# A change to a kernel

A Trainium2 kernel in raw Bass. Each change is traced through the code before it is run; then its result is given, and at the end why.

## The inputs

From the reference program:

~~~python
D_MODEL = 1024
BATCH = 1
SEQ = 512
DEPTH = 1
D_MIX = D_MODEL
D_GROUP = D_MIX // 4
HEAD_DIM = 64
N_HEADS = D_GROUP // HEAD_DIM
Q_BLOCK = 128
RWKV_LORA = 32
CONV_WIDTH = 4
LRU_C = 8.0
RMS_EPS = 1e-6
GN_EPS = 64e-5
N_RWKV_SHIFT = 3 * D_GROUP + 2 * RWKV_LORA
N_IN = 14 * D_GROUP + N_HEADS + 2 * RWKV_LORA
DEPTH_2 = 2
GRID_W = 64
CTX_LEN = 256
N_MIXERS = 4
GROUP_W = D_MODEL // N_MIXERS
MIX_W = N_MIXERS * GROUP_W
N_FOURIER = GROUP_W // HEAD_DIM
N_DIFF = GROUP_W // HEAD_DIM
DIFF_QK = HEAD_DIM // 2
DIFF_V = HEAD_DIM
N_NA = GROUP_W // HEAD_DIM
NA_KH_MAX = 8
NA_KW = 16
N_GMLP = GROUP_W // HEAD_DIM
CHUNK = 128
D_FF = 2816
CONV_W = 3
ROPE_BASE = 10000.0
EPS = 1e-6
IN_W = GROUP_W + 3 * GROUP_W + 3 * GROUP_W + 2 * GROUP_W
_drawn_inputs = setup_inputs
def setup_inputs(seed=0):
    out = dict(first_inputs(seed))
    for name, value in second_inputs(seed + 1).items():
        if name != "x":
            out[name + "_2"] = value
    return out
def setup_inputs(seed=0):
    import zlib
    import numpy as np
    out = dict(_drawn_inputs(seed))
    spreads = {}
    factors = {'rwkv_w2': 8.0,
     'rwkv_a0': 4.527,
     'rwkv_a2': 4.866,
     'rwkv_k_k': 4.205,
     'rwkv_k_a': 3.335,
     'rwkv_ln_g': 4.309,
     'rwkv_ln_b': 8.0,
     'lru_b_a': 8.0,
     'lru_b_x': 8.0,
     'g_mix_2': 8.0,
     'g_ffn_2': 6.663,
     'diff_qn_2': 8.0,
     'diff_kn_2': 8.0,
     'diff_lam_2': 8.0,
     'diff_subln_2': 64.0,
     'na_qn_2': 8.0,
     'na_kn_2': 8.0,
     'na_rpb_2': 64.0,
     'gmlp_norm_2': 8.0,
     'gmlp_b_2': 8.0,
     'ffn_conv_b_2': 7.089}
    for name, (base, spread) in spreads.items():
        noise = np.random.default_rng([zlib.crc32(name.encode()), seed]).standard_normal(out[name].shape)
        drawn = base * np.exp(spread * noise) if base else spread * noise
        out[name] = jnp.asarray(drawn.astype(out[name].dtype))
    for name, factor in factors.items():
        out[name] = (out[name] * factor).astype(out[name].dtype)
    return out
~~~

## The kernel

This version passes the check below. Parts that the changes do not touch are left out, as marked.

~~~python
from contextlib import ExitStack
import numpy as np
import concourse.bass as bass
from concourse import mybir
F32 = mybir.dt.float32
F32R = mybir.dt.float32r
ALU = mybir.AluOpType
ACT = mybir.ActivationFunctionType
AX = mybir.AxisListType.X
ds = bass.ds
P = 128
D = 1024
KD = D // P
S = 512
C = 256
NT = S // P
CT = C // P
MT = NT + CT
G = 256
H = 4
HD = 64
# ... lines 22 to 33 left out
FQ, FK, SQ, SK, RR, RK, RV, MISC, LX, GATE = 0, 2, 4, 6, 8, 10, 12, 14, 15, 17
# ... lines 35 to 38 left out
MOD_GROUPS = MOD_UNITS // 4
CONST, CONST_FIRST = {}, {}
# ... lines 41 to 67 left out
ROWS_FIRST = 2 * G
# ... lines 69 to 74 left out
        self.sem = ctx.enter_context(nc.semaphore(name))
        self.n = 0
        self.base = 0
    def up(self, instruction, by=1):
        instruction.then_inc(self.sem, by)
        self.n += by
        return self.n
# ... lines 82 to 88 left out
def meet(K):
    goal = K.met.n + 4
    @K.block.tensor
    def _(e):
        e.drain().then_inc(K.met.sem, 1)
        e.wait_ge(K.met.sem, goal)
    @K.block.vector
    def _(e):
        e.drain().then_inc(K.met.sem, 1)
        e.wait_ge(K.met.sem, goal)
    @K.block.scalar
    def _(e):
        e.drain().then_inc(K.met.sem, 1)
        e.wait_ge(K.met.sem, goal)
    @K.block.gpsimd
    def _(e):
        e.drain().then_inc(K.met.sem, 1)
        e.wait_ge(K.met.sem, goal)
    K.met.n = goal
    start_phase(K)
def arena(K, ctx, name, shape, dtype=F32):
    K.serial += 1
    return ctx.enter_context(K.nc.sbuf_tensor(f"{name}_{K.serial}", shape, dtype))
# ... lines 112 to 118 left out
def const(K, name, rows=slice(0, P)):
    if name in CONST:
        a, b = CONST[name]
        return K.cst[rows, a:b]
    a, b = CONST_FIRST[name]
    return K.cst_first[rows, a:b]
def prm(K, name, col=0, n=1, rows=slice(0, P)):
    a = PRM[name][0] + col
    return K.prm[rows, a:a + n]
def row(K, name, first=0, n=G):
    a = ROW[name][0] + first
    return K.rows_first[:, a:a + n] if a < ROWS_FIRST else K.rows[:, a - ROWS_FIRST:a - ROWS_FIRST + n]
def stream_weights(K, n_units):
    @K.block.sync
    def _(sp):
        for j in range(RING):
            sp.dma_start(K.ring[:, j], K.w_units[j]).then_inc(K.slot_full[j].sem, 16)
        with sp.Fori(0, n_units // RING - 1) as i:
            for j in range(RING):
                sp.wait_ge(K.unit_used.sem, i * RING + j + 1)
                sp.dma_start(K.ring[:, j], K.w_units[ds(i * RING + (j + RING), 1)]
                             .rearrange("u p n -> (u p) n")).then_inc(K.slot_full[j].sem, 16)
        for u in range(n_units - n_units % RING, n_units):
            sp.wait_ge(K.unit_used.sem, u - RING + 1)
            sp.dma_start(K.ring[:, u % RING], K.w_units[u]).then_inc(K.slot_full[u % RING].sem, 16)
def rms_phase(K, src, dst, parts, room=None):
# ... lines 145 to 147 left out
    with ExitStack() as ctx:
# ... lines 149 to 151 left out
        def _(act):
            exp_and_log(act)
            for n, (c0, w, _, shift) in enumerate(parts):
# ... lines 155 to 159 left out
                link(act, K.act_step, act.activation(rstd[:, c0:c0 + w], K.ps[n][:, 0:w], ACT.Ln,
                                                     bias=K.eps[:, 0:1], scale=1.0 / D))
# ... lines 162 to 170 left out
        def _(pe):
            for n, (c0, w, _, _) in enumerate(parts):
                for k in range(KD):
                    pe.wait_ge(square.sem, square.base + n * KD + k + 1)
                    mm = pe.matmul(K.ps[n][:, 0:w], const(K, "ones"), sq[:, k, 0:w],
                                   start=(k == 0), stop=(k == KD - 1))
                stat.up(mm)
# ... lines 178 to 197 left out
    def _(act):
        for k in range(KD):
            high_ready.up(act.copy(dst[0][:, k, 0:w], src[:, k, 0:w]))
    @K.block.vector
    def _(dve):
        for k in range(KD):
            dve.wait_ge(high_ready.sem, high_ready.base + k + 1)
            dve.tensor_tensor(dst[1][:, k, 0:w], src[:, k, 0:w], dst[0][:, k, 0:w].bitcast(F32), ALU.subtract)
    meet(K)
def split_high(K, act, i, j, guard=True):
# ... lines 208 to 251 left out
    def _(dve):
        def empty(i, j):
            dve.wait_ge(K.unit_done.sem, i * RING + (j + K.unit_done.base + 1))
            evac_main(dve, i * RING + j, K.ps[j]).then_inc(main_free.sem, 1)
        def unit(i, j):
            split_low(K, dve, i, j + 1)
            empty(i, j)
        dve.sem_inc(main_free.sem, RING)
        split_low(K, dve, 0, 0)
        in_turns(dve, count - 1, unit)
        empty(*divmod(count - 1, RING))
# ... lines 263 to 273 left out
        split_high(K, act, 0, 0, guard=False)
# ... lines 275 to 284 left out
def project_tokens(K, buf, tiles, moving):
    tile_done = K.signals["tile_done"]
# ... lines 287 to 303 left out
    def _(dve):
        for j in range(units):
            split_low(K, dve, 0, j)
        for m in range(min(NT, tiles)):
            dve.wait_ge(tile_done.sem, tile_done.base + m + 1)
            dve.tensor_copy(buf[:, m, :], K.ps[m][:, :])
    @K.block.scalar
    def _(act):
        for j in range(units):
            split_high(K, act, 0, j, guard=j > 0)
        for m in range(NT, tiles):
            act.wait_ge(tile_done.sem, tile_done.base + m + 1)
            act.copy(buf[:, m, :], K.ps[m][:, :])
# ... lines 317 to 319 left out
    meet(K)
def softmax_attention(K, items, scale, neg_lam=None, beside=None):
    n_comp = len(items[0]["scores"])
    scored, max_ready, exped, weighted, turned_up, turned_out, mixed, put = (K.signals[n] for n in (
        "scored", "max_ready", "exped", "weighted", "turned_up", "turned_out", "mixed", "put"))
    n_items = len(items)
    kmax = max(i["kw"] for i in items)
    biased = items[0]["bias"] is not None
# ... lines 328 to 330 left out
    with ExitStack() as ctx:
# ... lines 332 to 341 left out
        def _(pe):
            def scores(t):
                for c in range(n_comp):
# ... lines 345 to 347 left out
                    for group in items[t]["scores"][c]:
# ... lines 349 to 353 left out
            def turn(t):
# ... lines 355 to 360 left out
                for b in range(items[t]["kw"] // P):
                    mm = pe.transpose(K.psum[:, 4 * S + b * P:4 * S + b * P + P],
                                      probs[:, t % 2, 0, b * P:b * P + P], const(K, "ident"))
                turned_up.up(mm)
            def mix(t):
# ... lines 366 to 368 left out
                tiles = items[t]["tiles"]
                for b, tile in enumerate(tiles):
                    mm = pe.matmul(K.ps[out_bank + t % 2][:, 0:HD], turned[:, t % 2, b * P:b * P + P],
                                   items[t]["v"](tile), start=(b == 0), stop=(b == len(tiles) - 1))
                mixed.up(mm)
            for t in range(n_items + 2):
                if t < n_items:
                    scores(t)
                if beside:
                    beside(pe)
# ... lines 379 to 383 left out
        def _(dve):
            def maxima(t):
                kw, bias = items[t]["kw"], items[t]["bias"]
                for c in range(n_comp):
                    dve.wait_ge(scored.sem, scored.base + t * n_comp + c + 1)
                    m = neg_max[:, t, c:c + 1]
                    if bias is None:
# ... lines 391 to 395 left out
                    ins = dve.scalar_tensor_tensor(logits[:, t % 2, 0:S], score_tile(t, c, 0, S), scale, bias,
# ... lines 397 to 402 left out
            def combine(t):
                kw = items[t]["kw"]
# ... lines 405 to 410 left out
            def copy_turned(t):
# ... lines 412 to 414 left out
                w = min(items[t]["kw"], S)
                turned_out.up(dve.tensor_copy(turned[:, t % 2, 0:w], K.psum[:, 4 * S:4 * S + w]))
            def output(t):
                dve.wait_ge(mixed.sem, mixed.base + t + 1)
                src = K.ps[out_bank + t % 2][:, 0:HD]
                if n_comp == 1:
                    link(dve, K.dve_step, dve.reciprocal(inv[:, t, :], row_sum[:, t, :]))
                    put.up(dve.tensor_scalar(items[t]["out"], src, inv[:, t, 0:1], None, ALU.mult))
                else:
                    put.up(dve.tensor_copy(items[t]["out"], src))
# ... lines 425 to 434 left out
        def _(act):
            def exponentials(t):
                kw, bias = items[t]["kw"], items[t]["bias"]
                if t >= 2:
                    act.wait_ge(turned_up.sem, turned_up.base + t - 1)
                for c in range(n_comp):
                    act.wait_ge(max_ready.sem, max_ready.base + t * n_comp + c + 1)
                    src = logits[:, t % 2, 0:kw] if bias is not None else score_tile(t, c, 0, kw)
                    exped.up(act.activation(probs[:, t % 2, c, 0:kw], src, ACT.Exp, bias=neg_max[:, t, c:c + 1],
                                            scale=1.0 if bias is not None else scale,
# ... lines 445 to 456 left out
        meet(K)
def to_feature_major(K, y, tiles, put):
    turned_up, put_done = K.signals["turned_up"], K.signals["put"]
    @K.block.tensor
    def _(pe):
        for u in range(2):
            for n, m in enumerate(tiles):
                mm = pe.transpose(K.ps[u][:, n * P:n * P + P], y[:, m, u * P:u * P + P], const(K, "ident"))
            turned_up.up(mm)
    @K.block.vector
    def _(dve):
        for u in range(2):
            dve.wait_ge(turned_up.sem, turned_up.base + u + 1)
            put_done.up(put(dve, u, K.ps[u][:, 0:len(tiles) * P]))
    meet(K)
def forgetting_attention(K, p, v, y):
    gates, = (K.signals[n] for n in ("prepared",))
    rows = slice(64, 64 + H)
    with ExitStack() as ctx:
# ... lines 476 to 479 left out
        def _(dve):
            dve.memset(cum[:, :], 0.0)
            link(dve, K.dve_step, dve.tensor_scalar(x[rows, :], p[rows, MISC, PAD:PAD + S],
                                                    prm(K, "b_f", rows=rows), None, ALU.add))
            gates.up(dve.tensor_scalar(a[rows, :], x[rows, :], -1.0, None, ALU.mult))
            dve.wait_ge(K.signals["soft"].sem, K.signals["soft"].base + 1)
            link(dve, K.dve_step, dve.tensor_scalar(x[rows, :], x[rows, :], 0.0, -1.0, ALU.min, ALU.mult))
            link(dve, K.dve_step, dve.tensor_tensor(x[rows, :], x[rows, :], a[rows, :], ALU.add))
            link(dve, K.dve_step, dve.tensor_tensor_scan(cum[rows, :], const(K, "keep_all", rows), x[rows, :], 0.0,
                                                         ALU.mult, ALU.add))
        @K.block.scalar
        def _(act):
            exp_and_log(act)
            act.wait_ge(gates.sem, gates.base + 1)
            for func, scale, bias in ((ACT.Abs, 1.0, 0.0), (ACT.Exp, -1.0, 0.0)):
                link(act, K.act_step, act.activation(a[rows, :], a[rows, :], func, scale=scale))
            K.signals["soft"].up(act.activation(a[rows, :], a[rows, :], ACT.Ln, bias=K.one[rows, 0:1]))
        meet(K)
        items = []
        for h in range(H):
            i, r = h // 2, slice(64 * (h % 2), 64 * (h % 2) + HD)
            for t in range(NT):
                kw = (t + 1) * P
                q = p[r, FQ + i, PAD + t * P:PAD + t * P + P]
                items.append(dict(
                    scores=[[[(q, p[r, FK + i, PAD:PAD + kw], 0, kw),
                              (const(K, "head_row")[:, h * P:h * P + P], cum[:, 0:kw], 0, kw),
# ... lines 507 to 513 stand in the diff
    with ExitStack() as ctx:
        z = arena(K, ctx, "stick_z", [P, 2, S])
        e = arena(K, ctx, "stick_e", [P, 2, S])
        sp = arena(K, ctx, "stick_softplus", [P, 2, NT, S])
        w = arena(K, ctx, "stick_weights", [P, 2, NT, S])
        steps = [(h, t) for h in range(H) for t in reversed(range(NT))]
        @K.block.tensor
        def _(pe):
# ... lines 522 to 529 left out
            def sums(n):
# ... lines 531 to 535 left out
                pe.matmul(bank[:, t * P:S], const(K, "tri_ge"), sp[:, h % 2, t, t * P:S],
                          start=True, stop=False, skip_group_check=True)
                for j in range(t + 1, NT):
                    pe.matmul(bank[:, j * P:S], const(K, "ones"), sp[:, h % 2, j, j * P:S],
                              start=False, stop=False, skip_group_check=True)
                summed.up(pe.matmul(bank[:, t * P:t * P + P], const(K, "ident"), const(K, "stick_big"),
# ... lines 542 to 545 left out
                    pe.wait_ge(put.sem, put.base + h - 1)
                bank = K.ps[4 + h % 2]
                for m in range(NT):
                    for t in range(m + 1):
                        mm = pe.matmul(bank[:, m * HD:m * HD + HD], w[:, h % 2, t, m * P:m * P + P],
                                       v[:, t, h * HD:h * HD + HD], start=(t == 0), stop=(t == m))
                mixed.up(mm)
# ... lines 553 to 559 stand in the diff
                    mix(n // NT - 1)
            mix(H - 1)
        @K.block.scalar
        def _(act):
            def soft(n):
                h, t = steps[n]
                src = K.ps[n % 2][:, t * P:S]
# ... lines 567 to 570 left out
                act.activation(z[:, n % 2, t * P:S], src, ACT.Identity, scale=HD ** -0.5)
                link(act, K.act_step, act.activation(e[:, n % 2, t * P:S], src, ACT.Abs, scale=HD ** -0.5))
                link(act, K.act_step, act.activation(e[:, n % 2, t * P:S], e[:, n % 2, t * P:S], ACT.Exp,
                                                     scale=-1.0))
                zed.up(act.activation(e[:, n % 2, t * P:S], e[:, n % 2, t * P:S], ACT.Ln, bias=K.one[:, 0:1]))
# ... lines 576 to 587 left out
        def _(dve):
            def soft(n):
# ... lines 590 to 597 left out
                softp.up(dve.tensor_tensor(part, part, const(K, "strict_t"), ALU.mult))
# ... lines 599 to 616 left out
            output(H - 1)
        meet(K)
def rg_lru(K, p, out):
    conv, gated, rate_ready, done = (K.signals[n] for n in ("prepared", "scored", "exped", "weighted"))
    with ExitStack() as ctx:
# ... lines 622 to 629 left out
        def _(pool):
            K.loaded_late.up(pool.dma_start(w[:, :, :], K.lru_w_dram.rearrange("p (a b) -> p a b", a=4)), 16)
        w_value = K.loaded_late.n
        @K.block.vector
        def _(dve):
            for i in range(2):
                x = lambda k: p[:, LX + i, PAD - 3 + k:PAD - 3 + k + S]
                cw = lambda k: prm(K, "conv_w", 2 * k + i)
                link(dve, K.dve_step, dve.tensor_scalar(xc[:, i], x(0), cw(0), prm(K, "conv_b", i),
# ... lines 639 to 643 left out
                conv.up(ins)
# ... lines 645 to 655 left out
        def _(pe):
            pe.wait_ge(K.loaded_late.sem, w_value)
            for i in range(2):
                pe.wait_ge(conv.sem, conv.base + i + 1)
                pe.matmul(K.ps[2 * i][:, :], w[:, i], xc[:, i], start=True, stop=True)
                gated.up(pe.matmul(K.ps[2 * i + 1][:, :], w[:, 2 + i], xc[:, i], start=True, stop=True))
        @K.block.scalar
        def _(act):
            t0, t1 = th[:, 0, 0:2], th[:, 0, 2:4]
            link(act, K.act_step, act.activation(t0, prm(K, "lam", 0, 2), ACT.Abs))
            link(act, K.act_step, act.activation(t0, t0, ACT.Exp, scale=-1.0))
            link(act, K.act_step, act.activation(t0, t0, ACT.Ln, bias=K.one[:, 0:1]))
            link(act, K.act_step, act.activation(t1, prm(K, "lam", 0, 2), ACT.Relu, scale=-1.0))
            link(act, K.act_step, act.activation(t1[:, 0:1], t1[:, 0:1], ACT.Identity, bias=t0[:, 0:1]))
            link(act, K.act_step, act.activation(t1[:, 1:2], t1[:, 1:2], ACT.Identity, bias=t0[:, 1:2]))
            link(act, K.act_step, act.activation(s8[:, :], t1, ACT.Identity, scale=-8.0))
            act.wait_ge(gated.sem, gated.base + 2)
            for i in range(2):
                act.activation(r[:, i], K.ps[2 * i][:, :], ACT.Sigmoid, bias=prm(K, "b_a", i))
                link(act, K.act_step, act.activation(g[:, i], K.ps[2 * i + 1][:, :], ACT.Sigmoid,
                                                     bias=prm(K, "b_x", i)))
# ... lines 677 to 684 left out
        meet(K)
def rwkv(K, p, y):
    sig = K.signals
    with ExitStack() as ctx:
# ... lines 689 to 698 left out
        inner = ctx.enter_context(ExitStack())
        shifted = arena(K, inner, "shifted", [P, S])
        low = arena(K, inner, "low_rank", [P, S])
        lora = arena(K, inner, "lora", [64, G])
# ... lines 703 to 705 left out
        def _(pool):
            K.loaded_late.up(pool.dma_start(lora[:, :], K.lora_dram), 16)
        lora_value = K.loaded_late.n
# ... lines 709 to 711 left out
        def _(dve):
            for n, u in enumerate((MISC, RR, RR + 1, RK, RK + 1, RV, RV + 1)):
                rows = slice(0, 64) if u == MISC else slice(0, P)
                if n:
                    dve.wait_ge(mixed.sem, mixed.base + n)
                cur, prev = p[rows, u, PAD:PAD + S], p[rows, u, PAD - 1:PAD - 1 + S]
                link(dve, K.dve_step, dve.tensor_tensor(shifted[rows, :], prev, cur, ALU.subtract))
                mixed.up(dve.scalar_tensor_tensor(cur, shifted[rows, :], prm(K, "mu", (n - 1) % 7, rows=rows), cur,
                                                  ALU.mult, ALU.add))
            dve.wait_ge(mixed.sem, mixed.base + 7)
            dve.tensor_scalar(one_less[:, :], prm(K, "k_a", 0, 2), -1.0, 1.0, ALU.mult, ALU.add)
            for i in range(2):
                ins = dve.tensor_scalar(kk[:, i], k[:, i], prm(K, "k_k", i), None, ALU.mult)
# ... lines 725 to 727 left out
            for i in range(2):
                ins = dve.tensor_tensor_scan(cl[:, i], const(K, "chunk_keep"), nd[:, i], 0.0, ALU.mult, ALU.add)
            link(dve, K.dve_step, ins)
            kk_out.up(dve.tensor_tensor(nd[:, :, :], cl[:, :, :], nd[:, :, :], ALU.subtract))
            for i in range(2):
                ins = dve.tensor_scalar(t0[:, i], rate[:, i], prm(K, "k_a", i), one_less[:, i:i + 1],
# ... lines 734 to 736 left out
            for i in range(2):
                dve.scalar_tensor_tensor(rkr[:, i], r[:, i], prm(K, "r_k", i), k[:, i], ALU.mult, ALU.mult)
# ... lines 739 to 751 left out
        def _(act):
# ... lines 753 to 756 left out
            for i in range(2):
                act.activation(nd[:, i], K.ps[i][:, :], ACT.Sigmoid, bias=prm(K, "w0", i))
                ins = act.activation(rate[:, i], K.ps[2 + i][:, :], ACT.Sigmoid, bias=prm(K, "a0", i))
# ... lines 760 to 770 left out
        def _(pe):
            pe.wait_ge(K.loaded_late.sem, lora_value)
# ... lines 773 to 790 left out
        def _(pe):
            for q, x in enumerate((kk, rate, k, v)):
                for i in range(2):
                    if q == 3:
                        pe.wait_ge(turned_out[i].sem, turned_out[i].base + 1)
                    for c in range(NT):
                        mm = pe.transpose(K.ps[(2 * q + i) % 6][:, c * P:c * P + P], x[:, i, c * P:c * P + P],
                                          const(K, "ident"))
                    turned_up.up(mm)
        @K.block.vector
        def _(dve):
            for n in range(0, 8, 2):
                dve.wait_ge(turned_up.sem, turned_up.base + n + 1)
                ins = dve.tensor_copy(tok[n // 2][:, :, 0:P], K.ps[n % 6][:, :].rearrange("p (c f) -> p c f", c=NT))
                turned_out[0].up(ins)
        @K.block.scalar
        def _(act):
            for n in range(1, 8, 2):
                act.wait_ge(turned_up.sem, turned_up.base + n + 1)
                turned_out[1].up(act.copy(tok[n // 2][:, :, P:2 * P],
                                          K.ps[n % 6][:, :].rearrange("p (c f) -> p c f", c=NT)))
        meet(K)
        rwkv_chunks(K, kk, rate, k, r, a_tok, b_tok, k_tok, v_tok, decay_end, rkr, p, y)
def rwkv_chunks(K, ad, bd, kd, rd, a_tok, b_tok, k_tok, v_tok, decay_end, rkr, p, y):
    sig = K.signals
    produced, taken, x_ready, x_used, m_up, m_out, t_up, t_out, w_up, w_out, u_up, u_out, y_up, y_out, s_out = (
# ... lines 817 to 820 left out
    with ExitStack() as ctx:
# ... lines 822 to 832 left out
        def _(pe):
            for c in range(NT):
                tc_ = slice(c * CH, c * CH + CH)
                if c:
                    pe.wait_ge(y_out.sem, y_out.base + c)
                    pe.wait_ge(s_out.sem, s_out.base + c + 1)
                else:
                    pe.wait_ge(s_out.sem, s_out.base + 1)
# ... lines 841 to 960 left out
        def _(act):
            for n in range(NT * (LEVELS - 1)):
                act.wait_ge(m_up.sem, m_up.base + n + 1)
                if n:
                    act.wait_ge(t_up.sem, t_up.base + n)
                m_out.up(act.copy(m_mat[:, :, :, :].rearrange("p e i t -> p (e i t)"), K.ps[6][:, :]))
# ... lines 967 to 992 left out
        def _(act):
            exp_and_log(act)
            act.wait_ge(centred.sem, centred.base + 1)
            squared.up(act.activation(sqh, yh, ACT.Square))
            act.wait_ge(centred.sem, centred.base + 2)
            link(act, K.act_step, act.activation(stats2[:, :], stats2[:, :], ACT.Ln, bias=K.gn_eps[:, 0:1],
                                                 scale=1.0 / HD))
            inv.up(act.activation(stats2[:, :], stats2[:, :], ACT.Exp, scale=-0.5))
        meet(K)
def modulation_units(K, pe, n):
    for _ in range(min(n, MOD_UNITS - K.units_modulated)):
# ... lines 1004 to 1013 left out
def finish_modulation(K):
    rows, per_layer = 2 * MOD_GROUPS, MOD_GROUPS // 2
    summed, copied, turned_up = (K.signals[n] for n in ("summed", "prepared", "turned_up"))
    with ExitStack() as ctx:
        by_row = arena(K, ctx, "mods_by_row", [P, S])
        @K.block.tensor
        def _(pe):
            modulation_units(K, pe, MOD_UNITS)
            summed.up(pe.drain())
            pe.wait_ge(copied.sem, copied.base + 1)
            for j in range(4):
                mm = pe.transpose(K.ps[0][:, j * rows:(j + 1) * rows], by_row[0:rows, j * P:j * P + P],
                                  const(K, "ident", slice(0, rows))[:, 0:rows])
            turned_up.up(mm)
        @K.block.vector
        def _(dve):
# ... lines 1030 to 1032 left out
            bias = prm(K, "b_ada", 0, 2 * 6 * KD)
# ... lines 1034 to 1046 left out
def modulated_norm(K, layer, which, with_ctx, h, room=None):
# ... lines 1048 to 1052 left out
def query_key_norms(K, layer, p, with_ctx_q, rope):
    jobs = []
    for u, name, block, width in ((DK, "dkn", "block32", 32), (NK, "nkn", "block64", 64),
                                  (DQ, "dqn", "block32", 32), (NQ, "nqn", "block64", 64)):
# ... lines 1057 to 1061 left out
    with ExitStack() as ctx:
# ... lines 1063 to 1066 left out
        def _(act):
# ... lines 1068 to 1072 left out
            def root(n):
# ... lines 1074 to 1077 left out
                link(act, K.act_step, act.activation(rs[:, n % 2, 0:w], K.ps[n % 2][:, 0:w], ACT.Ln,
                                                     bias=K.eps[:, 0:1], scale=1.0 / width))
# ... lines 1080 to 1087 left out
        def _(pe):
            for n, (u, _, block, _, c0, w) in enumerate(jobs):
                pe.wait_ge(squared.sem, squared.base + n + 1)
                if n >= 2:
                    pe.wait_ge(inv.sem, inv.base + n - 1)
                summed.up(pe.matmul(K.ps[n % 2][:, 0:w], const(K, block), sq[:, n % 2, 0:w],
                                    start=True, stop=True))
        @K.block.vector
        def _(dve):
            for n, (u, name, _, _, c0, w) in enumerate(jobs):
                dve.wait_ge(inv.sem, inv.base + n + 1)
                done.up(dve.scalar_tensor_tensor(p[:, u, c0:c0 + w], p[:, u, c0:c0 + w], prm(K, name, layer),
                                                 rs[:, n % 2, 0:w], ALU.mult, ALU.mult))
        meet(K)
        @K.block.tensor
        def _(pe):
            for n, u in enumerate((DK, DK + 1, DQ, DQ + 1)):
                summed.up(pe.matmul(K.ps[n][:, :], const(K, "rope_swap"), p[:, u, 0:S], start=True, stop=True))
        @K.block.vector
        def _(dve):
            for n, u in enumerate((DK, DK + 1, DQ, DQ + 1)):
                dve.wait_ge(summed.sem, summed.base + n + 1)
                dve.tensor_tensor(p[:, u, 0:S], p[:, u, 0:S], rope[:, 0], ALU.mult)
                link(dve, K.dve_step, dve.tensor_tensor(turned[:, n], K.ps[n][:, :], rope[:, 1], ALU.mult))
                dve.tensor_tensor(p[:, u, 0:S], p[:, u, 0:S], turned[:, n], ALU.add)
        meet(K)
def fourier(K, p, dft, parts):
    first_up, first_out, second_up, put = (K.signals[n] for n in ("scored", "exped", "mixed", "put"))
    jobs = [(i, c0, w) for c0, w in parts for i in range(2)]
    with ExitStack() as ctx:
# ... lines 1118 to 1146 left out
        src = lambda q, w: K.psum[:, q * S:q * S + w].rearrange("p (t f) -> p t f", f=2 * P) if w == S \
# ... lines 1148 to 1164 left out
        def _(dve):
            first(dve, 0, dve.tensor_copy)
        @K.block.scalar
        def _(act):
            first(act, 1, act.copy)
        meet(K)
def differential_attention(K, layer, p, v, y, tiles, key_tiles, key0):
    with ExitStack() as ctx:
# ... lines 1173 to 1177 left out
        def _(dve):
            link(dve, K.dve_step, dve.tensor_tensor(prod[:, :, :], l4[:, 0:4:2], l4[:, 1:4:2], ALU.mult))
            summed.up(dve.tensor_reduce(neg_lam[:, 0:2], prod[:, :, :], AX, ALU.add))
            dve.wait_ge(exped.sem, exped.base + 1)
            link(dve, K.dve_step, dve.tensor_tensor(neg_lam[:, 2:3], neg_lam[:, 1:2], neg_lam[:, 0:1], ALU.subtract))
            dve.tensor_scalar(neg_lam[:, 3:4], neg_lam[:, 2:3], -lambda_init(layer), None, ALU.add)
        @K.block.scalar
        def _(act):
            act.wait_ge(summed.sem, summed.base + 1)
            exped.up(act.activation(neg_lam[:, 0:2], neg_lam[:, 0:2], ACT.Exp))
        meet(K)
        kw = len(key_tiles) * P
        items = []
# ... lines 1191 to 1203 left out
def neighbourhood_attention(K, layer, p, v, y, tiles, key_tiles, key0, bias):
    kw = len(key_tiles) * P
    items = []
# ... lines 1207 to 1218 left out
def head_norm(K, src, gain, tiles, factor=1.0):
# ... lines 1220 to 1222 left out
    with ExitStack() as ctx:
# ... lines 1224 to 1227 left out
        def _(act):
            exp_and_log(act)
            squared.up(act.activation(sq[:, :, :], src[:, m, :], ACT.Square))
            act.wait_ge(summed.sem, summed.base + 1)
            link(act, K.act_step, act.activation(st[:, :, :], st[:, :, :], ACT.Ln, bias=K.eps[:, 0:1],
                                                 scale=1.0 / HD))
            inv.up(act.activation(st[:, :, :], st[:, :, :], ACT.Exp, scale=-0.5))
        @K.block.vector
        def _(dve):
# ... lines 1237 to 1239 left out
            for t in range(n):
                ins = dve.tensor_tensor(
                    src[:, tiles[0] + t, :].rearrange("p (h d) -> p h d", d=HD),
                    src[:, tiles[0] + t, :].rearrange("p (h d) -> p h d", d=HD),
                    st[:, t, :].unsqueeze(2).to_broadcast([P, H, HD]), ALU.mult)
            link(dve, K.dve_step, ins)
            for t in range(n):
                dve.scalar_tensor_tensor(src[:, tiles[0] + t, :], src[:, tiles[0] + t, :], factor, gain,
                                         ALU.mult, ALU.mult)
        meet(K)
def chunk_gmlp(K, layer, uv, y, tiles, ws):
    mixed, put = K.signals["mixed"], K.signals["put"]
    @K.block.tensor
    def _(pe):
        for n, m in enumerate(tiles):
            for h in range(H):
                mm = pe.matmul(K.ps[n][:, h * HD:h * HD + HD], ws[:, h], uv[:, m, G + h * HD:G + h * HD + HD],
                               start=True, stop=True)
            mixed.up(mm)
    @K.block.vector
    def _(dve):
        for n, m in enumerate(tiles):
            dve.wait_ge(mixed.sem, mixed.base + n + 1)
            for h in range(H):
                c = slice(h * HD, h * HD + HD)
                ins = dve.scalar_tensor_tensor(y[:, m, c], K.ps[n][:, c], prm(K, "gmlp_b", layer * H + h),
                                               uv[:, m, c], ALU.add, ALU.mult)
    meet(K)
def feed_forward(K, layer, with_ctx):
    W = S + C if with_ctx else S
    conv, gate_done, emptied = K.signals["conv"], K.signals["silu"], K.signals["main_free"]
# ... lines 1271 to 1276 left out
    with ExitStack() as ctx:
# ... lines 1278 to 1280 left out
        inner = ctx.enter_context(ExitStack())
        z = arena(K, inner, "z", [P, 4, ZW])
        t = arena(K, inner, "conv_out", [P, 4, S + C])
        @K.block.gpsimd
        def _(pool):
            pool.memset(z[:, :, :], 0.0)
        meet(K)
# ... lines 1288 to 1302 left out
        def _(act):
            def empty(i, j):
                act.wait_ge(K.unit_done.sem, i * RING + (j + K.unit_done.base + 1))
                act.wait_ge(conv.sem, i * RING + (j + conv.base + 1))
# ... lines 1307 to 1309 left out
                if j % 2:
                    act.wait_ge(conv.sem, i * RING + (j + conv.base + RING))
# ... lines 1312 to 1320 left out
        def _(dve):
            def convolve(i, j):
                tile = (j % 2) * KF + j // 2
                column = lambda c: K.prm[:, ds(i * 2 + (c + tile), 1)]
# ... lines 1325 to 1328 left out
                for tap in range(3):
                    if tap:
                        dve.wait_ge(K.conv_step.sem, i * STEPS + (K.conv_step.base + at + tap))
                    for s, (c0, w, z0) in enumerate(spans):
                        to, src = t[:, j, c0:c0 + w], z[:, j, z0 - 1 + tap:z0 - 1 + tap + w]
                        if tap == 0:
                            ins = dve.tensor_scalar(to, src, column(wc), column(bc), ALU.mult, ALU.add)
                        else:
                            ins = dve.scalar_tensor_tensor(to, src, column(wc + 44 * tap), to, ALU.mult, ALU.add)
                    ins.then_inc(conv.sem if tap == 2 else K.conv_step.sem, 1)
                if j % 2:
                    dve.wait_ge(conv.sem, i * RING + (j + conv.base + RING + 1))
# ... lines 1341 to 1347 left out
            dve.sem_inc(conv.sem, RING)
# ... lines 1349 to 1353 left out
        conv.n += RING + 2 * KF
# ... lines 1355 to 1359 left out
        meet(K)
        inner.close()
        if K.probe:
            K.probe(f"hid{layer}", hid[:, :, 0:S])
        put, ctx_put, high_ready, low_ready = (K.signals[n] for n in ("put", "ctx_put", "high_ready", "low_ready"))
# ... lines 1365 to 1441 left out
        for s in (K.unit_used, K.unit_done, K.high_split, high_ready, low_ready):
            s.n += KF
        K.unit += KF
        meet(K)
SIGNALS = ("met", "act_step", "dve_step", "conv_step", "unit_used", "loaded_late", "unit_done", "high_split",
           "high_ready", "low_ready", "square", "stat", "rstd", "normed", "main_free", "ctx_free",
# ... lines 1448 to 1454 stand in the diff
        K = Kit()
        K.nc, K.serial, K.unit = nc, 0, 0
        K.probe = probe
        K.signals = {n: Signal(nc, ctx, n) for n in SIGNALS}
        K.met, K.unit_used, K.loaded_late = (K.signals[n] for n in ("met", "unit_used", "loaded_late"))
        K.unit_done, K.high_split = K.signals["unit_done"], K.signals["high_split"]
        K.act_step, K.dve_step, K.conv_step = (K.signals[n] for n in ("act_step", "dve_step", "conv_step"))
        K.slot_full = [Signal(nc, ctx, f"slot_full{j}") for j in range(RING)]
        K.w_units, K.lru_w_dram, K.lora_dram = dram["w_units"], dram["lru_w"], dram["lora"]
        sb = lambda name, shape: ctx.enter_context(nc.sbuf_tensor(name, shape, F32))
        K.psum = ctx.enter_context(nc.psum_tensor("psum", [P, 8 * S], F32))
        K.ps = [K.psum[:, j * S:(j + 1) * S] for j in range(8)]
        K.ring = sb("ring", [P, RING, KD * P])
        K.xT = sb("xT", [P, KD, S + C])
        K.w_high, K.w_low = arena_pair(K, ctx, "unit", [P, 2, KD * P])
        K.cst = sb("constants", [P, width(CONST)])
        K.prm = sb("parameters", [P, NPRM])
        K.rows = sb("row_parameters", [P, NROW - ROWS_FIRST])
        K.mods = sb("mods", [P, 2, 6 * KD, 2])
        K.gains = sb("gains", [P, 2, 2, 2, KD])
        scal = sb("scalars", [P, 8])
        K.eps, K.gn_eps, K.one, K.half, K.minus_half = (scal[:, j:j + 1] for j in range(5))
        first = ctx.enter_context(ExitStack())
        K.cst_first = arena(K, first, "constants_first", [P, width(CONST_FIRST)])
# ... lines 1479 to 1493 stand in the diff
            for at, value in ((K.eps, EPS), (K.gn_eps, GN_EPS), (K.one, 1.0), (K.half, HALF),
                              (K.minus_half, -HALF)):
                pool.memset(at, value)
            pool.memset(K.cond[:, :, :], 0.0)
        stream_weights(K, N_UNITS)
        @K.block.tensor
        def _(pe):
            pe.sem_inc(K.unit_done.sem, 1)
        K.unit_done.n = 1
        meet(K)
        first_block(K)
        first.close()
        second_block(K, dram)
        @K.block.sync
        def _(sp):
            sp.wait_ge(K.met.sem, K.met.n)
            sp.dma_start(dram["out"], K.xT[:, :, 0:S]).then_inc(K.signals["stored"].sem, 16)
            sp.wait_ge(K.signals["stored"].sem, 16)
def first_block(K):
    @K.block.scalar
    def _(act):
        act.activation(K.cond[:, :, 2 * MOD_GROUPS - 2:2 * MOD_GROUPS],
                       prm(K, "c", 0, 2 * KD).rearrange("p (s k) -> p k s", s=2), ACT.Silu)
    outer = ExitStack()
    with ExitStack() as ctx:
        K.yT = arena(K, outer, "yT", [P, KD, S])
        p = arena(K, ctx, "p", [P, N1F, PAD + S])
        v = arena(K, ctx, "v", [P, NT, 2 * G])
        inner = ctx.enter_context(ExitStack())
        h = arena_pair(K, inner, "h", [P, KD, S])
        rms_phase(K, K.xT, h, [(0, S, lambda k: prm(K, "norm_g", k), None)], (K.yT, v[:, 0, :]))
# ... lines 1525 to 1530 stand in the diff
        inner.close()
        y = arena(K, ctx, "y", [P, NT, G])
        if K.probe:
            K.probe("p", p[:, :, PAD:]); K.probe("v", v[:, :, :])
        @K.block.scalar
        def _(act):
            for u in range(GATE, GATE + 8):
                act.activation(p[:, u, PAD:], p[:, u, PAD:], ACT.Silu)
        meet(K)
        K.modulation_first, K.units_modulated = K.unit, 0
# ... lines 1541 to 1543 left out
        tiles = range(NT)
        forgetting_attention(K, p, v[:, :, 0:G], y)
        if K.probe:
            K.probe("fox", y[:, :, :])
        to_feature_major(K, y, tiles, gated(0))
        stick_breaking_attention(K, p, v[:, :, G:2 * G], y)
        if K.probe:
            K.probe("stick", y[:, :, :])
        to_feature_major(K, y, tiles, gated(1))
# ... lines 1553 to 1559 left out
        to_feature_major(K, y, tiles, gated(2))
# ... lines 1561 to 1564 left out
    with outer, ExitStack() as ctx:
# ... lines 1566 to 1570 left out
    rms_phase(K, K.xT, K.xT, [(0, S, lambda k: prm(K, "final_g", k), None)])
# ... lines 1572 to 1577 left out
def second_block(K, dram):
    @K.block.vector
    def _(dve):
        dve.tensor_scalar(prm(K, "dqn", 0, 2), prm(K, "dqn", 0, 2), 32 ** -0.5, None, ALU.mult)
        dve.tensor_scalar(prm(K, "nqn", 0, 2), prm(K, "nqn", 0, 2), HD ** -0.5, None, ALU.mult)
    meet(K)
    if K.probe:
        K.probe("mods", K.mods[:, :, :, :])
    for layer in range(2):
        ctx_out = layer == 0
        outer = ExitStack()
        K.yT = arena(K, outer, "yT", [P, KD, S + C])
        mixers(K, layer, ctx_out, dram)
        if K.probe:
            K.probe(f"y2_{layer}", K.yT[:, :, 0:(S + C if ctx_out else S)])
# ... lines 1593 to 1599 left out
        with outer, ExitStack() as ctx:
            parts = arena_pair(K, ctx, "y", [P, KD, S + C])
            split_phase(K, K.yT, parts, S + C if ctx_out else S)
            if ctx_out:
                K.ctx_gain = arena(K, ctx, "ctx_gain", [P, KD, C])
            project(K, KD, ctx_out, lat, cnt, parts)
            if ctx_out:
                @K.block.vector
                def _(dve):
                    dve.tensor_tensor(K.xT[:, :, S:S + C], K.xT[:, :, S:S + C], K.ctx_gain[:, :, :], ALU.add)
                meet(K)
        if K.probe:
            K.probe(f"xa_{layer}", K.xT[:, :, :])
        feed_forward(K, layer, ctx_out)
        if K.probe:
            K.probe(f"xb_{layer}", K.xT[:, :, :])
def mixers(K, layer, ctx_out, dram):
    late = K.loaded_late
    lat_tiles, ctx_tiles, all_tiles = range(NT), range(NT, MT), range(MT)
    with ExitStack() as ctx:
        p = arena(K, ctx, "p", [P, N2F, S + C])
        v = arena(K, ctx, "v", [P, MT, 4 * P])
        uv = arena(K, ctx, "uv", [P, MT, 4 * P])
        y = arena(K, ctx, "y", [P, MT, G])
        inner = ctx.enter_context(ExitStack())
        h = arena_pair(K, inner, "h", [P, KD, S + C])
        modulated_norm(K, layer, 0, True, h, (K.yT[:, :, 0:S], y[:, 0:3, :].rearrange("p m f -> p (m f)")))
        def feature(first):
            return (lambda dve, u, bank: dve.tensor_copy(at_unit(p, u + first, 0, S), bank[:, :]),
                    lambda act, u, bank: act.copy(at_unit(p, u + first, S, S + C), bank[:, 0:C]))
        project(K, 4, True, *feature(0), h)
        project(K, 6, ctx_out, *feature(4), h)
        project_tokens(K, v, MT, h)
        project_tokens(K, uv, MT if ctx_out else NT, h)
        inner.close()
# ... lines 1635 to 1650 stand in the diff
        def turn_all(first):
# ... lines 1652 to 1674 stand in the diff
        if ctx_out:
# ... lines 1676 to 1692 stand in the diff
def width(table):
    return max(b for _, b in table.values())
def constant_tables():
    tables = [np.zeros((P, width(x)), np.float32) for x in (CONST, CONST_FIRST)]
    i, j = np.arange(P)[:, None], np.arange(P)[None, :]
    def put(name, value):
        a, b = CONST.get(name) or CONST_FIRST[name]
        tables[name not in CONST][:, a:b] = value
# ... lines 1701 to 1710 left out
    head_row = np.zeros((P, H, P))
    for h in range(H):
# ... lines 1713 to 1722 left out
    put("window", np.where((k >= c0) & (k < c0 + 16), 0.0, NEG))
# ... lines 1724 to 1729 left out
    return tables
# ... lines 1731 to 1749 left out
def lay_out(a):
    cols = lambda w, at, n: w[:, at:at + n]
    g = G
    w1 = a["w_in"][0]
    at = {n: o for n, o in zip(("fq", "fk", "fv", "fg", "ff", "sq", "sk", "sv", "sg", "rw", "rg", "lx", "lg"),
                               np.cumsum([0, g, g, g, g, H, g, g, g, g, 3 * g + 2 * R, g, g]))}
    rw = at["rw"]
    first = [cols(w1, at[n], g) for n in ("fq", "fk", "sq", "sk")]
    first += [cols(w1, rw, 3 * g), cols(w1, rw + 3 * g, 2 * R), cols(w1, at["ff"], H),
              np.zeros((D, P - 2 * R - H), np.float32)]
# ... lines 1760 to 1770 left out
        up = a["ffn_up_2"][l].reshape(D, 2, KF, P).transpose(0, 2, 1, 3).reshape(D, 2 * FF)
# ... lines 1772 to 1778 left out
    for name, src in (("norm_g", "norm_g"), ("w0", "rwkv_w0"), ("a0", "rwkv_a0"), ("k_k", "rwkv_k_k"),
# ... lines 1780 to 1783 left out
        put(name, a[src])
    put("c", a["c_ctx_2"], KD)
    put("mu", np.concatenate([a["rwkv_mu"][0], np.zeros(64, np.float32)]))
    prm_table[64:64 + H, PRM["b_f"][0]] = a["b_forget"][0]
    for name, src, n in (("dqn", "diff_qn_2", 4), ("dkn", "diff_kn_2", 4), ("nqn", "na_qn_2", 2), ("nkn", "na_kn_2", 2)):
        put(name, np.tile(a[src], (1, n)))
    put("gmlp_b", a["gmlp_b_2"])
    row_table = np.concatenate([a["rwkv_ln_g"][0], a["rwkv_ln_b"][0], np.tile(a["diff_subln_2"], (1, H)).ravel(),
# ... lines 1792 to 1794 left out
    for n, src in enumerate(("lru_w_a", "lru_w_x")):
        for i in range(2):
            for e in range(2):
                lru_w[64 * e:64 * e + HD, 2 * n + i, 64 * e:64 * e + HD] = a[src][0, 2 * i + e]
# ... lines 1799 to 1803 left out
    bias = np.zeros((2, HD, 2, H, 16, HD), np.float32)
    for e in range(2):
        bias[e, :, :, :, e:e + 15] = spread.transpose(3, 0, 1, 2, 4)
    constants, constants_first = constant_tables()
    tokens = lambda x: np.ascontiguousarray(x.reshape(-1, KD, P).transpose(2, 1, 0))
    return {
        "x": tokens(a["x"][0]), "ctx": tokens(a["ctx_2"][0]), "w_units": w_units,
        "constants": constants, "constants_first": constants_first, "parameters": prm_table, "row_parameters": row_table,
        "lru_w": lru_w.reshape(P, -1), "lora": np.ascontiguousarray(lora), "dft": dft_table(), "rope": rope_table(),
        "gmlp_ws": np.ascontiguousarray(a["gmlp_ws_2"].transpose(3, 0, 1, 2)),
        "na_bias": bias.reshape(P, 2, H, 16, HD),
    }
def kernel(**inputs):
    import concourse.bacc as bacc
    from concourse.bass_utils import run_bass_kernel_spmd
    arrays = lay_out({k: np.asarray(v) for k, v in inputs.items()})
    nc = bacc.Bacc("TRN2", target_bir_lowering=False, num_devices=1)
    dram = {n: nc.dram_tensor(f"in_{n}", v.shape, F32, kind="ExternalInput").ap() for n, v in arrays.items()}
    dram["out"] = nc.dram_tensor("out_x", (P, KD, S), F32, kind="ExternalOutput").ap()
    build(nc, dram)
    r = run_bass_kernel_spmd(nc, [{f"in_{n}": v for n, v in arrays.items()}], core_ids=[0])
    out = r.results[0]["out_x"]
    return out.transpose(2, 1, 0).reshape(1, S, D)
~~~

## The check

Each version is built for the chip and then run in the instruction-level simulator with its race detector on. The run must end, and the outputs must be finite and agree with the reference within bounds. A version can fail by a data race, a semaphore race, a deadlock, NaN or inf, wrong values, a read of memory that it has not written, or a refusal by the build. The simulator fills memory that was never written with NaN and refuses most reads of bytes that still belong to an earlier tile.

## Change 1, to the kernel above

~~~diff
--- before.py
+++ after.py
@@ -507,7 +507,7 @@
                               (const(K, "ident"), const(K, "causal_add"), t * P, P)]]],
                     kw=kw, tiles=range(t + 1), bias=None,
                     v=lambda m, h=h: v[:, m, h * HD:h * HD + HD], out=y[:, t, h * HD:h * HD + HD]))
-        softmax_attention(K, items, HD ** -0.5, beside=lambda pe: modulation_units(K, pe, 2))
+        softmax_attention(K, items, HD ** -0.5, beside=lambda pe: modulation_units(K, pe, 1))
 def stick_breaking_attention(K, p, v, y):
     scored, zed, softp, summed, diff, weighed, mixed, put = (K.signals[n] for n in (
         "scored", "exped", "soft", "summed", "prepared", "weighted", "mixed", "put"))
@@ -553,7 +553,7 @@
             for n in range(len(steps) + 1):
                 if n < len(steps):
                     scores(n)
-                modulation_units(K, pe, 2)
+                modulation_units(K, pe, 1)
                 if n >= 1:
                     sums(n - 1)
                 if n % NT == 1 and n > NT:
@@ -1448,7 +1448,7 @@
            "scored", "max_ready", "exped", "weighted", "turned_up", "turned_out", "mixed", "put",
            "ctx_put", "prepared", "soft", "summed", "produced", "taken", "x_ready", "x_used",
            "m_up", "m_out", "t_up", "t_out", "w_up", "w_out", "u_up", "u_out", "y_up", "y_out",
-           "s_out", "tile_done", "conv", "silu", "pair_done", "loaded", "stored")
+           "s_out", "tile_done", "conv", "silu", "pair_done", "loaded", "loaded_rest", "stored")
 N_UNITS = N1F + N1T + KD + MOD_UNITS + 2 * (N2F + 8 + KD + 44 + 22)
 def build(nc, dram, probe=None):
     with ExitStack() as ctx:
@@ -1479,15 +1479,17 @@
         K.rows_first = arena(K, first, "row_parameters_first", [P, ROWS_FIRST])
         K.cond = arena(K, first, "cond", [P, KD, 4 * MOD_GROUPS - 2])
         K.block = ctx.enter_context(nc.Block())
-        loaded = K.signals["loaded"]
+        loaded, K.loaded_rest = K.signals["loaded"], K.signals["loaded_rest"]
         @K.block.scalar
         def _(act):
             for dst, src in ((K.xT[:, :, 0:S], dram["x"]), (K.cst[:, :], dram["constants"]),
-                             (K.cst_first[:, :], dram["constants_first"]),
-                             (K.prm[:, :], dram["parameters"]), (K.rows[:, :], dram["row_parameters"][:, ROWS_FIRST:]),
+                             (K.prm[:, :], dram["parameters"])):
+                loaded.up(act.dma_start(dst, src), 16)
+            for dst, src in ((K.cst_first[:, :], dram["constants_first"]),
+                             (K.rows[:, :], dram["row_parameters"][:, ROWS_FIRST:]),
                              (K.rows_first[:, :], dram["row_parameters"][:, 0:ROWS_FIRST]),
                              (K.xT[:, :, S:S + C], dram["ctx"])):
-                loaded.up(act.dma_start(dst, src), 16)
+                K.loaded_rest.up(act.dma_start(dst, src), 16)
             act.wait_ge(loaded.sem, loaded.n)
         @K.block.gpsimd
         def _(pool):
@@ -1525,6 +1527,9 @@
         @K.block.gpsimd
         def _(pool):
             pool.memset(p[:, :, 0:PAD], 0.0)
+        @K.block.scalar
+        def _(act):
+            act.wait_ge(K.loaded_rest.sem, K.loaded_rest.n)
         project(K, N1F, False,
                 lambda dve, u, bank: dve.tensor_copy(at_unit(p, u, PAD, PAD + S), bank[:, :]), None, h)
         project_tokens(K, v, NT, h)
@@ -1635,16 +1640,27 @@
         if K.probe:
             K.probe(f"p2_{layer}", p[:, :, 0:S])
         tiles = all_tiles if ctx_out else lat_tiles
+        rope = arena(K, ctx, "rope", [P, 2, S])
+        ws = arena(K, ctx, "gmlp_ws", [P, H, P])
+        bias = arena(K, ctx, "bias", [P, H, 16, HD])
         with ExitStack() as inner:
             dft = arena(K, inner, "dft", [P, 2, NT, S])
             @K.block.gpsimd
             def _(pool):
-                late.up(pool.dma_start(dft[:, :, :, :], dram["dft"]), 16)
-                pool.wait_ge(late.sem, late.n)
+                for table, src in ((dft[:, :, :, :], dram["dft"]), (ws[:, :, :], dram["gmlp_ws"][:, layer]),
+                                   (rope[:, :, :], dram["rope"]), (bias[:, :, :, :], dram["na_bias"][:, layer])):
+                    late.up(pool.dma_start(table, src), 16)
+                pool.wait_ge(late.sem, late.n - 3 * 16)
             @K.block.scalar
             def _(act):
                 act.activation(uv[:, 0:len(tiles), :], uv[:, 0:len(tiles), :], ACT.Gelu_apprx_tanh)
             meet(K)
+            @K.block.gpsimd
+            def _(pool):
+                pool.wait_ge(late.sem, late.n)
+                for h in range(H):
+                    pool.tensor_tensor(bias[:, h], bias[:, h],
+                                       const(K, "window").unsqueeze(1).to_broadcast([P, 16, HD]), ALU.add)
             fourier(K, p, dft, [(0, S)] + ([(S, C)] if ctx_out else []))
         def put_unit(first, c0):
             return lambda dve, u, psum: dve.tensor_copy(K.yT[:, first + u, c0:c0 + psum.shape[1]], psum)
@@ -1652,23 +1668,10 @@
             to_feature_major(K, y, lat_tiles, put_unit(first, 0))
             if ctx_out:
                 to_feature_major(K, y, ctx_tiles, put_unit(first, S))
-        with ExitStack() as inner:
-            ws = arena(K, inner, "gmlp_ws", [P, H, P])
-            @K.block.gpsimd
-            def _(pool):
-                late.up(pool.dma_start(ws[:, :, :], dram["gmlp_ws"][:, layer]), 16)
-                pool.wait_ge(late.sem, late.n)
-            head_norm(K, uv[:, :, G:2 * G], row(K, "gmlp_g", layer * G), tiles)
-            chunk_gmlp(K, layer, uv, y, tiles, ws)
-            turn_all(6)
-        with ExitStack() as inner:
-            rope = arena(K, inner, "rope", [P, 2, S])
-            @K.block.gpsimd
-            def _(pool):
-                late.up(pool.dma_start(rope[:, :, :], dram["rope"]), 16)
-                pool.wait_ge(late.sem, late.n)
-            meet(K)
-            query_key_norms(K, layer, p, ctx_out, rope)
+        head_norm(K, uv[:, :, G:2 * G], row(K, "gmlp_g", layer * G), tiles)
+        chunk_gmlp(K, layer, uv, y, tiles, ws)
+        turn_all(6)
+        query_key_norms(K, layer, p, ctx_out, rope)
         if K.probe:
             K.probe(f"qk_{layer}", p[:, :, 0:S])
         differential_attention(K, layer, p, v, y, lat_tiles, all_tiles, 0)
@@ -1676,17 +1679,7 @@
             differential_attention(K, layer, p, v, y, ctx_tiles, ctx_tiles, S)
         head_norm(K, y, row(K, "subln", layer * G), tiles, 1.0 - lambda_init(layer))
         turn_all(2)
-        with ExitStack() as inner:
-            bias = arena(K, inner, "bias", [P, H, 16, HD])
-            @K.block.gpsimd
-            def _(pool):
-                late.up(pool.dma_start(bias[:, :, :, :], dram["na_bias"][:, layer]), 16)
-                pool.wait_ge(late.sem, late.n)
-                for h in range(H):
-                    pool.tensor_tensor(bias[:, h], bias[:, h],
-                                       const(K, "window").unsqueeze(1).to_broadcast([P, 16, HD]), ALU.add)
-            meet(K)
-            neighbourhood_attention(K, layer, p, v, y, lat_tiles, all_tiles, 0, bias)
+        neighbourhood_attention(K, layer, p, v, y, lat_tiles, all_tiles, 0, bias)
         if ctx_out:
             neighbourhood_attention(K, layer, p, v, y, ctx_tiles, ctx_tiles, S, None)
         turn_all(4)
~~~

### Trace

1. Hunks in order.
   - Forgetting attention: `beside` runs `modulation_units(K, pe, 1)` instead of 2.
   - Stick-breaking attention: the same change in its tensor loop.
   - `SIGNALS`: one new semaphore, `loaded_rest`.
   - Start-up: xT, constants and parameters stay on `loaded`. `cst_first`, `rows`, `rows_first` and the context half of xT move to `loaded_rest`.
   - `first_block`: ACT waits on `loaded_rest` before `project`.
   - `mixers`, top: `rope`, `ws` and `bias` become long-lived arenas. Four pool DMAs are issued together on `late`, with a wait on `late.n - 3 * 16`; after `meet`, pool waits for the rest and adds the window to `bias`.
   - `mixers`, later: three load blocks with their waits, and two `meet` calls, are removed.

2. Modulation counts. Softmax runs `for t in range(n_items + 2)`, with 16 items, so there are 18 calls. The stick loop runs `len(steps) + 1` = 17 times. Consumed units fall from 36 + 34 = 70 to 18 + 17 = 35. Could units be lost? `for _ in range(min(n, MOD_UNITS - K.units_modulated))` is a running count, and `finish_modulation` calls `modulation_units(K, pe, MOD_UNITS)`. The table `prm(K, "b_ada", 0, 2 * 6 * KD)` has 96 columns, which fits 96 units, so 61 are left after these two loops instead of 26. Units are still consumed in stream order, so the ring waits `K.unit_used` keep their sequence. The body is left out, but its argument is only a count. Closed.

3. Start-up, `loaded`. Three DMAs raise it to 48, and ACT waits `loaded.n` = 48, the full sum, so every one has landed. After `meet`, the first readers are the Silu on `prm(K, "c")` and the first `rms_phase`, which reads xT columns 0 to 511, `prm` and `const(K, "ones")`. Is "ones" in the late table? The same routine serves norms in the second block, after `first.close()` frees `cst_first`, so "ones" belongs to `CONST`. Closed.

4. Start-up, `loaded_rest`. Four DMAs raise it to 64. ACT waits `K.loaded_rest.n` = 64, again the full sum, before its share of `project`. Could another engine read `cst_first` or `rows_first` first? The printed readers (`const(K, "tri_ge")`, `const(K, "causal_add")` and others) come after `project_tokens`, which ends in `meet(K)`. There ACT's drain and increment follow its wait, and the other engines need its share of `goal`. `project` and `project_tokens` show no read of those tables in printed lines. The context half of xT is read in `second_block`. Closed by that `meet`.

5. Space in `mixers`. New standing bytes per partition: rope 2·512·4 = 4096, ws 4·128·4 = 2048, bias 4·16·64·4 = 16384, together 22528. With dft at 2·4·512·4 = 16384 that is 38912. `inner.close()` has just returned the h pair, 2·8·768·4 = 49152, so 10240 bytes remain below that earlier peak before Fourier's own arenas, whose lines are left out. The full total cannot be formed. Feed-forward must hold a comparable amount (hid 22·768·4 = 67584 with h, z and t). Nothing printed shows an overflow.

6. The arenas reuse bytes that h held. h's last readers are the tensor matmuls of `project_tokens`, which ends in `meet`; pool issues its DMAs after that. Closed.

7. The `late` wait. Let B be `late.n` before the block; earlier users wait for their own totals, so the semaphore is at B. The loop issues dft, ws, rope and bias back to back, each `up(..., 16)`: `late.n` goes B+16, B+32, B+48, B+64. Nothing waits between them. Then `pool.wait_ge(late.sem, late.n - 3 * 16)` asks for B+16. The intent is that this means dft has landed. Does it?
   - These are GpSimd-issued transfers. The Trainium skill's page on DMA says that a transfer runs on up to 16 engines that finish independently, each posting +1, and that with two DMAs in flight on one semaphore a wait for the first's total can pass on the later one's early completions. It asks for one semaphore per in-flight slot.
   - By hand: ws moves 2048 bytes per partition, dft 16384. If 10 engines have finished dft and 6 of those have also finished ws, `late` stands at B+16 while 6 engines still write dft.
   - Do same-queue DMAs finish in issue order? The same page says that issue on one engine or queue does not order completion, and that nothing orders DMAs across the 16 engines.
   So B+16 can be met by increments of four different DMAs.

8. Does a later line close it before dft is read? After the wait, pool enters `meet(K)`, which drains the engine. The next wait, `pool.wait_ge(late.sem, late.n)` for B+64, comes after the `meet`, and only pool executes it. `fourier` then starts on the tensor engine, whose reads of dft are ordered only by that `meet`. Pool's second wait joins the others only at a `meet` inside `fourier`. The wait for B+16 is an ambiguous wait.

9. The remaining tables. Pool's window add follows the full wait of B+64, so `bias` has landed. `const(K, "window")` sits in SBUF, as does `bias`, and GpSimd may read SBUF; the operands equal those in the removed block. ws is read in `chunk_gmlp`, rope in `query_key_norms`, bias in `neighbourhood_attention`. All come after `fourier`'s closing `meet`, where pool's drain follows both its wait and the add. Closed.

10. Removed meets. The one before `query_key_norms` is replaced by `turn_all(6)`, whose `to_feature_major` ends in `meet(K)`; `turn_all(2)` does the same before neighbourhood attention. `head_norm` begins after `fourier`'s `meet`. Closed.

11. Weighing. Modulation counts, the split start-up loads and the moved tables hold on printed lines. Space cannot be totalled but has no visible fault. The partial wait on `late` is wrong by construction in both layers: B+16 can be reached by increments from four outstanding transfers. The ambiguous wait is met before the dft read, so a semaphore race is the forecast, with a data race on dft as the next most likely label.

Verdict before the run: it fails with a semaphore race (chance of passing: 6 in 100).

### Result

The version failed with a semaphore race.

~~~text
SemaphoreRace: Pool (I-4989) waits for semaphore $105 loaded_late >= 48, which can be met by Pool (I-4968) (incremented it to 48) and also by Pool (I-4971) (incremented it to 96): on hardware the wait may pass after either.
~~~

## Trying a fix

Steps 7 and 8 found it: the wait for `loaded_late` >= 48 is the dft wait, I-4968 incremented it to 48, and I-4971, to 96, is the last of the four loads. The dft load needs its own count; a second semaphore keeps all four in flight.

~~~diff
--- before.py
+++ after.py
@@ -1449,5 +1449,5 @@
            "ctx_put", "prepared", "soft", "summed", "produced", "taken", "x_ready", "x_used",
            "m_up", "m_out", "t_up", "t_out", "w_up", "w_out", "u_up", "u_out", "y_up", "y_out",
-           "s_out", "tile_done", "conv", "silu", "pair_done", "loaded", "loaded_rest", "stored")
+           "s_out", "tile_done", "conv", "silu", "pair_done", "loaded", "loaded_rest", "loaded_tables", "stored")
 N_UNITS = N1F + N1T + KD + MOD_UNITS + 2 * (N2F + 8 + KD + 44 + 22)
 def build(nc, dram, probe=None):
@@ -1620,5 +1620,5 @@
             K.probe(f"xb_{layer}", K.xT[:, :, :])
 def mixers(K, layer, ctx_out, dram):
-    late = K.loaded_late
+    late, tables = K.loaded_late, K.signals["loaded_tables"]
     lat_tiles, ctx_tiles, all_tiles = range(NT), range(NT, MT), range(MT)
     with ExitStack() as ctx:
@@ -1648,8 +1648,9 @@
             @K.block.gpsimd
             def _(pool):
-                for table, src in ((dft[:, :, :, :], dram["dft"]), (ws[:, :, :], dram["gmlp_ws"][:, layer]),
-                                   (rope[:, :, :], dram["rope"]), (bias[:, :, :, :], dram["na_bias"][:, layer])):
-                    late.up(pool.dma_start(table, src), 16)
-                pool.wait_ge(late.sem, late.n - 3 * 16)
+                late.up(pool.dma_start(dft[:, :, :, :], dram["dft"]), 16)
+                for table, src in ((ws[:, :, :], dram["gmlp_ws"][:, layer]), (rope[:, :, :], dram["rope"]),
+                                   (bias[:, :, :, :], dram["na_bias"][:, layer])):
+                    tables.up(pool.dma_start(table, src), 16)
+                pool.wait_ge(late.sem, late.n)
             @K.block.scalar
             def _(act):
@@ -1658,5 +1659,5 @@
             @K.block.gpsimd
             def _(pool):
-                pool.wait_ge(late.sem, late.n)
+                pool.wait_ge(tables.sem, tables.n)
                 for h in range(H):
                     pool.tensor_tensor(bias[:, h], bias[:, h],
~~~

In each layer only dft now raises `loaded_late`, and its wait asks for the full count. The three other loads raise `loaded_tables` to 48 in layer 0 and 96 in layer 1, and each wait counts all of them; layer 1's loads come after layer 0's wait. No bytes are added, only one semaphore. The remaining risk is a second fault behind the first, in the removed `meet` calls or the left-out modulation lines; the printed order speaks against it. Chance of passing: 88 in 100.

The patched version passed the check.

The run confirms that the check passes once `dft` has its own count; the patched version was not run on a chip. The patch cures the fault: the four loads stay in flight together, no wait is added, and all it costs is one more semaphore. The printed waits on the start-up loads already ask for full sums, so they need no such mending. No run tested the other hunks alone.

## Why change 1 failed

The rule is in the Trainium skill's page on DMA: a transfer's engines finish independently and each posts its own increment, so two transfers in flight on one semaphore let a wait for the first's total pass on the second's. The unchanged kernel issued one late load at a time here and waited for its whole total, which protected these lines. The page reports stale reads on trn2 from two DMAs in flight on one semaphore.

The trace in hindsight. Step 7 decided it, with the mix of increments that makes B+16 ambiguous. A data race on `dft` was not reported, and `fourier`'s own reads are in left-out lines. The patched version keeps the split start-up loads, the halved modulation counts, the standing tables and the removal of the `meet` calls, so in the simulator the matters of steps 2, 4, 5, 9 and 10 did not end in a fault. Step 2 took 96 modulation units from a table width, since the line that sets `MOD_UNITS` is left out; step 5 could not form the space total, and step 4 did not see which names `CONST_FIRST` holds.

To carry over. When several loads are in flight on one semaphore, check every wait for less than their full sum: it does not tell which transfer has landed, even from one queue, unless each increment that it leaves out is ordered after the wait or after the increments that it counts.
